# A change to a kernel

A Trainium2 kernel in Tile. Each change is traced through the code before it is run; then its result is given, and at the end why.

## The inputs

From the reference program:

~~~python
D_MODEL = 2048
BATCH = 1
SEQ = 256
DEPTH = 1
HEAD_DIM = 64
Q_BLOCK = 128
A_GROUPS = ((128, 1), (512, 4), (2048, 16))
A_HEADS_PER_GROUP = 4
A_HEADS = A_HEADS_PER_GROUP * len(A_GROUPS)
B_HEADS = 8
B_KV_HEADS = 2
B_WINDOW = 128
C_HEADS = 12
C_KV_HEADS = 2
CMP_BLOCK = 32
CMP_STRIDE = 16
CMP_HIDDEN = 256
SLC_BLOCK = 64
SLC_TOPK = 16
C_WINDOW = 512
N_BRANCHES = 3
D_FF = 5632
RMS_EPS = 1e-6
NEG_INF = -1e30
A_OUT = A_HEADS_PER_GROUP * HEAD_DIM
B_OUT = B_HEADS * HEAD_DIM
C_OUT = C_HEADS * HEAD_DIM
A_QKV_COLS = 3 * A_HEADS * HEAD_DIM
B_Q_COLS = B_HEADS * HEAD_DIM
B_KV_COLS = 2 * B_KV_HEADS * HEAD_DIM
C_Q_COLS = C_HEADS * HEAD_DIM
C_KV_COLS = 6 * C_KV_HEADS * HEAD_DIM
C_GATE_COLS = 3 * C_HEADS
GATE_COLS = N_BRANCHES * D_MODEL
IN_COLS = A_QKV_COLS + B_Q_COLS + B_KV_COLS + C_Q_COLS + C_KV_COLS + C_GATE_COLS + GATE_COLS
kernel_name = 'hybrid_dilated_sink_nsa_macaron'
_drawn_inputs = setup_inputs
def setup_inputs(seed: int = 0) -> dict:
    key = jax.random.key(seed)
    ks = jax.random.split(key, 18)
    f32 = jnp.float32
    def dense(k, shape, fan_in):
        return jax.random.normal(k, shape, f32) * (fan_in ** -0.5)
    def gain(k, shape):
        return 1.0 + 0.05 * jax.random.normal(k, shape, f32)
    return {
        'x': jax.random.normal(ks[0], (BATCH, SEQ, D_MODEL), f32),
        'ffn1_norm': gain(ks[1], (DEPTH, D_MODEL)),
        'ffn1_w_gu': dense(ks[2], (DEPTH, D_MODEL, 2 * D_FF), D_MODEL),
        'ffn1_w_down': dense(ks[3], (DEPTH, D_FF, D_MODEL), D_FF),
        'mix_norm': gain(ks[4], (DEPTH, D_MODEL)),
        'w_in': dense(ks[5], (DEPTH, D_MODEL, IN_COLS), D_MODEL),
        'qk_gain': gain(ks[6], (DEPTH, 3, 2, HEAD_DIM)),
        'sinks': 0.5 * jax.random.normal(ks[7], (DEPTH, B_HEADS), f32),
        'cmp_pos': 0.02 * jax.random.normal(ks[8], (DEPTH, 2, CMP_BLOCK, HEAD_DIM), f32),
        'cmp_w1': dense(ks[9], (DEPTH, 2, CMP_BLOCK * HEAD_DIM, CMP_HIDDEN), CMP_BLOCK * HEAD_DIM),
        'cmp_w2': dense(ks[10], (DEPTH, 2, CMP_HIDDEN, HEAD_DIM), CMP_HIDDEN),
        'w_branch_a': dense(ks[11], (DEPTH, A_OUT, D_MODEL), A_OUT),
        'w_branch_b': dense(ks[12], (DEPTH, B_OUT, D_MODEL), B_OUT),
        'w_branch_c': dense(ks[13], (DEPTH, C_OUT, D_MODEL), C_OUT),
        'w_out': dense(ks[14], (DEPTH, D_MODEL, D_MODEL), D_MODEL),
        'ffn2_norm': gain(ks[15], (DEPTH, D_MODEL)),
        'ffn2_w_gu': dense(ks[16], (DEPTH, D_MODEL, 2 * D_FF), D_MODEL),
        'ffn2_w_down': dense(ks[17], (DEPTH, D_FF, D_MODEL), D_FF),
    }
def setup_inputs(seed=0):
    import zlib
    import numpy as np
    out = dict(_drawn_inputs(seed))
    spreads = {}
    factors = {'qk_gain': 3.224, 'sinks': 33.146, 'cmp_pos': 8.0, 'ffn2_norm': 2.906}
    for name, (base, spread) in spreads.items():
        noise = np.random.default_rng([zlib.crc32(name.encode()), seed]).standard_normal(out[name].shape)
        drawn = base * np.exp(spread * noise) if base else spread * noise
        out[name] = __import__('jax').numpy.asarray(drawn.astype(out[name].dtype))
    for name, factor in factors.items():
        out[name] = (out[name] * factor).astype(out[name].dtype)
    return out
~~~

## The kernel

This version passes the check below. Parts that the changes do not touch are left out, as marked.

~~~python
from contextlib import ExitStack
import numpy as np
import concourse.bass as bass
import concourse.tile as tile
from concourse import mybir
from concourse._compat import with_exitstack
F32 = mybir.dt.float32
F32R = mybir.dt.float32r
I32 = mybir.dt.int32
AF = mybir.ActivationFunctionType
OP = mybir.AluOpType
AX = mybir.AxisListType
T, D, FF = 256, 2048, 5632
KT = D // 128
EPS = 1e-6
BIG = 1e32
HUGE = 3e38
LOAD_KT = 4
SPLIT_KT = 2
RAW_BUFS, SPLIT_BUFS = 3, 4
SPLIT_AHEAD = 3
PACE = 2
C_QKV = 4644
SLOPE12 = [float(s) for s in np.float32(2.0) ** (-8.0 * np.arange(1, 13, dtype=np.float32) / 12)]
SLOPE8 = [float(s) for s in np.float32(2.0) ** (-8.0 * np.arange(1, 9, dtype=np.float32) / 8)]
class Ring:
    def __init__(self, items):
        self.free = list(items)
    def take(self):
        return self.free.pop(0)
    def give(self, item):
        self.free.append(item)
@with_exitstack
def hybrid_trunk_kernel(ctx, tc, x, ffn1_norm, ffn1_w_gu, ffn1_w_down, mix_norm, w_in, qk_gain, sinks, cmp_pos,
# ... lines 35 to 37 left out
    PE, ACT, DVE, POOL = nc.tensor, nc.scalar, nc.vector, nc.gpsimd
    ctx.enter_context(tc.manual_schedule())
    per = ctx.enter_context(tc.tile_pool(name="per", bufs=1))
    psum = ctx.enter_context(tc.tile_pool(name="psum", bufs=1, space=bass.MemoryType.PSUM))
    main = [psum.tile([128, 512], F32, name=f"main{i}") for i in range(4)]
    misc = [psum.tile([128, 512], F32, name=f"misc{i}") for i in range(4)]
    banks = Ring(misc)
    x_sb = per.tile([128, 2, D], F32, name="x_sb")
    xT = per.tile([128, KT, 2, T], F32R, name="xT")
    raws = [per.tile([128, LOAD_KT * 512], F32, name=f"raw{i}") for i in range(RAW_BUFS)]
    his = [per.tile([128, SPLIT_KT * 512], F32R, name=f"hi{i}") for i in range(SPLIT_BUFS)]
    los = [per.tile([128, SPLIT_KT * 512], F32R, name=f"lo{i}") for i in range(SPLIT_BUFS)]
    ident = per.tile([128, 128], F32, name="ident")
    rows = per.tile([128, 128], F32, name="rows")
    cols = per.tile([128, 128], F32, name="cols")
    dump = per.tile([128, 512], F32, name="dump")
    ssq = per.tile([128, 2, 4], F32, name="ssq")
    mhalf = per.tile([128, 16], F32, name="mhalf")
    rstd = {n: per.tile([128, 2], F32, name=f"rstd_{n}") for n in ("ffn1", "mix", "ffn2")}
    GAIN_ROW = {"ffn1": 0, "mix": 16, "ffn2": 32}
    POS_ROW, QK_ROW = 48, 80
    chains = []
    now = [0]
    def spawn(gen, phase, gap):
        chains.append([gen, phase, now[0] + gap])
    def run(phase):
        for c in list(chains):
            if c[1] == phase and c[2] <= now[0]:
                try:
                    c[1], gap = next(c[0])
                    c[2] = now[0] + gap
                    assert gap or c[1] == "pe" != phase
                except StopIteration:
                    chains.remove(c)
    loads, subs = [], []
    def add_load(src, nk, width, parts, ahead=None):
        li = len(loads)
        loads.append((src, nk, width))
        for k0, n, mm, before, after in parts:
            subs.append((li, k0, n, width, mm, before, after))
    def emit_load(li):
        src, nk, width = loads[li]
        nc.sync.dma_start(raws[li % RAW_BUFS][:, :nk * width].rearrange("p (k c) -> p k c", k=nk), src)
    def emit_split(si):
        li, k0, n, width, *_ = subs[si]
        raw = raws[li % RAW_BUFS][:, k0 * width:(k0 + n) * width]
        hi, lo = his[si % SPLIT_BUFS][:, :n * width], los[si % SPLIT_BUFS][:, :n * width]
        ACT.activation(hi, raw, AF.Copy)
        DVE.tensor_tensor(lo, raw, hi.bitcast(F32), op=OP.subtract)
    state = {"loaded": 0, "split": 0}
    def load_upto(n):
        while state["loaded"] < min(n, len(loads)):
            emit_load(state["loaded"])
            state["loaded"] += 1
    def split_upto(n):
        while state["split"] < min(n, len(subs)):
            load_upto(subs[state["split"]][0] + RAW_BUFS)
            emit_split(state["split"])
            state["split"] += 1
    def stream():
        for i, (_, _, nk, width, mm, before, after) in enumerate(subs):
            now[0] = i
            split_upto(i + SPLIT_AHEAD)
            if before:
                before()
            run("pre")
            split_upto(i + SPLIT_AHEAD + 1)
            run("mid")
            mm(his[i % SPLIT_BUFS][:, :nk * width].rearrange("p (k c) -> p k c", k=nk),
               los[i % SPLIT_BUFS][:, :nk * width].rearrange("p (k c) -> p k c", k=nk))
            if after:
                after()
            run("pe")
        while chains:
            now[0] += 1
            for phase in ("pre", "mid", "pe"):
                run(phase)
    chunk_no = [0]
    def add_chunk(w, rows0, nkt, c0, width, lhs, evac, before=None):
        bank = main[2 * (chunk_no[0] % 2):][:2]
        chunk_no[0] += 1
        wv = w[rows0:rows0 + 128 * nkt, c0:c0 + width].rearrange("(k p) c -> p k c", p=128)
        def mm_of(kt0, n):
            def mm(hi, lo):
                for k in range(n):
                    kt = kt0 + k
                    for tb in range(2):
                        o = bank[tb][:, :width]
                        PE.matmul(o, lhs(kt, 0, tb), hi[:, k], start=kt == 0, stop=False)
                        PE.matmul(o, lhs(kt, 0, tb), lo[:, k], start=False, stop=False)
                        PE.matmul(o, lhs(kt, 1, tb), hi[:, k], start=False, stop=kt == nkt - 1)
            return mm
        step = SPLIT_KT if not loads else LOAD_KT
        for l0 in range(0, nkt, step):
            ln = min(step, nkt - l0)
            parts = []
            for s0 in range(0, ln, SPLIT_KT):
                sn = min(SPLIT_KT, ln - s0)
                last = l0 + s0 + sn == nkt
                first = l0 + s0 == 0
                parts.append((s0, sn, mm_of(l0 + s0, sn), before if first else None,
                              (lambda: evac(bank)) if last else None))
            add_load(wv[:, l0:l0 + ln], ln, width, parts)
    def part(t):
        return lambda kt, p, tb: t[:, kt, p, tb * 128:(tb + 1) * 128]
    def part_of(name, st):
        return lambda kt, p, tb: st[name][:, kt, p, tb * 128:(tb + 1) * 128]
    def split_to(dst_hi, dst_lo, src, scale=None):
        if scale is None:
            ACT.activation(dst_hi, src, AF.Copy)
            DVE.tensor_tensor(dst_lo, src, dst_hi.bitcast(F32), op=OP.subtract)
        else:
            ACT.activation(dst_hi, src, AF.Copy, scale=scale)
            DVE.scalar_tensor_tensor(dst_lo, src, scale, dst_hi.bitcast(F32), op0=OP.mult, op1=OP.subtract)
    def x_squares(j):
        for tb in range(2):
            ACT.activation(dump, x_sb[:, tb, 512 * j:512 * (j + 1)], AF.Square, accum_out=ssq[:, tb, j:j + 1])
    def x_rstd(norm):
        r = rstd[norm]
        DVE.tensor_reduce(r, ssq, axis=AX.X, op=OP.add)
        DVE.tensor_scalar(r, r, 1.0 / D, EPS, op0=OP.mult, op1=OP.add)
        POOL.tensor_tensor(r, r, mhalf[:, :2], op=OP.pow)
    def x_prep(norm, j):
        g0 = GAIN_ROW[norm]
        got = []
        for half in range(2):
            while not banks.free:
                yield "pe", 1
            b = banks.take()
            got.append(b)
            bv = b.rearrange("p (k t) -> p k t", k=2)
            for k in range(2):
                kt = 4 * j + 2 * half + k
                for tb in range(2):
                    PE.transpose(bv[:, k, tb * 128:(tb + 1) * 128], x_sb[:, tb, kt * 128:(kt + 1) * 128], ident)
        yield "pre", 1
        for half, b in enumerate(got):
            bv = b.rearrange("p (k t) -> p k t", k=2)
            for k in range(2):
                kt = 4 * j + 2 * half + k
                split_to(xT[:, kt, 0], xT[:, kt, 1], bv[:, k], scale=cols[:, g0 + kt:g0 + kt + 1])
            banks.give(b)
            if half == 0 and now[0] < 0:
                yield "pre", 0
        yield "mid", 1
        x_squares(j)
        if j == 3:
            yield "mid", 1
            x_rstd(norm)
    def add_ffn(norm, w_gu, w_down, done):
        st = {}
        halves = [(0, 6), (6, 11)]
        def open_pools():
            st["ctx"] = es = ExitStack()
            p = es.enter_context(tc.tile_pool(name=f"{norm}_mid", bufs=1, reuse_waits="tile"))
            st["mid"] = p.tile([128, 24, 2, T], F32R, name=f"{norm}_midt")
            st["sg"] = [p.tile([128, 512], F32, name=f"{norm}_sg{i}") for i in range(2)]
            st["sil"] = [p.tile([128, 512], F32, name=f"{norm}_sil{i}") for i in range(4)]
            st["m"] = [p.tile([128, 512], F32, name=f"{norm}_m{i}") for i in range(4)]
        def gate_evac(c):
            def f(bank):
                for tb in range(2):
                    r = rstd[norm][:, tb:tb + 1]
                    ACT.activation(st["sg"][tb], bank[tb], AF.Sigmoid, scale=r)
                    DVE.scalar_tensor_tensor(st["sil"][2 * (c % 2) + tb], bank[tb], r, st["sg"][tb],
                                             op0=OP.mult, op1=OP.mult)
            return f
        def to_mid(c, kt0):
            m = [st["m"][2 * (c % 2) + tb] for tb in range(2)]
            got = []
            for half in range(2):
                while not banks.free:
                    yield "pe", 1
                b = banks.take()
                got.append(b)
                bv = b.rearrange("p (k t) -> p k t", k=2)
                for k in range(2):
                    for tb in range(2):
                        c0 = 128 * (2 * half + k)
                        PE.transpose(bv[:, k, tb * 128:(tb + 1) * 128], m[tb][:, c0:c0 + 128], ident)
            yield "pre", 1
            for half, b in enumerate(got):
                k0 = kt0 + 2 * half
                split_to(st["mid"][:, k0:k0 + 2, 0], st["mid"][:, k0:k0 + 2, 1], b.rearrange("p (k t) -> p k t", k=2))
                banks.give(b)
        def up_evac(c, kt0):
            def f(bank):
                for tb in range(2):
                    DVE.scalar_tensor_tensor(st["m"][2 * (c % 2) + tb], bank[tb], rstd[norm][:, tb:tb + 1],
                                             st["sil"][2 * (c % 2) + tb], op0=OP.mult, op1=OP.mult)
                spawn(to_mid(c, kt0), "pe", 1)
            return f
        def down_evac(j, last):
            def f(bank):
                for tb in range(2):
                    xs = x_sb[:, tb, 512 * j:512 * (j + 1)]
                    DVE.scalar_tensor_tensor(xs, bank[tb], 0.5, xs, op0=OP.mult, op1=OP.add)
                if last:
                    done(j)
                    if j == 3:
                        st["ctx"].close()
            return f
# ... lines 240 to 250 left out
    def late_rows_in():
        for r0, g in ((16, mix_norm), (32, ffn2_norm)):
            nc.scalar.dma_start(rows[r0:r0 + 16, :], g[0].rearrange("(a b) -> a b", b=128))
        nc.scalar.dma_start(rows[48:80, :], cmp_pos[0].rearrange("i (k j) d -> (i k) (j d)", j=2))
        for h in range(2):
            nc.scalar.dma_start(rows[80:86, 64 * h:64 * (h + 1)], qk_gain[0].rearrange("b i d -> (b i) d"))
    def row_cols(r0, r1, c0):
        b = banks.take()
        PE.transpose(b[:, :r1], rows[:r1, :], ident[:r1, :r1])
        DVE.tensor_copy(cols[:, c0:c0 + r1 - r0], b[:, r0:r1])
        banks.give(b)
    def setup():
        jp = dump.bitcast(I32)[:, :128]
        POOL.iota(jp, pattern=[[1, 128]], base=0, channel_multiplier=-1)
        DVE.tensor_scalar(ident, jp, 0.0, None, op0=OP.is_equal)
        POOL.memset(mhalf, -0.5)
        ACT.activation(dump[:, 128:130], mhalf[:, :2], AF.Sigmoid)
    def build_tables():
        p = tab_pool
        mk = lambda name, shape, dt=F32: p.tile(shape, dt, name=name)
        D = mk("tD", [128, 256])
# ... lines 272 to 274 left out
        DVE.tensor_scalar(m0, D, 0.0, None, op0=OP.is_ge)
        def table(dst, dist, mask, tmp):
            DVE.scalar_tensor_tensor(dst, dist, -1.0, mask, op0=OP.mult, op1=OP.mult)
            DVE.tensor_scalar(tmp, mask, -1.0, BIG, op0=OP.add, op1=OP.mult)
            DVE.tensor_tensor(dst, dst, tmp, op=OP.add)
        table(tabs["C"], D, m0, m2)
        yield "mid", 1
        DVE.scalar_tensor_tensor(m1, D, 127.5, m0, op0=OP.is_le, op1=OP.mult)
        table(tabs["B"], D, m1, m2)
        yield "mid", 1
        DVE.scalar_tensor_tensor(m1, D, 128.5, m0, op0=OP.is_le, op1=OP.mult)
# ... lines 286 to 307 left out
        for h in range(8):
            POOL.memset(tabs["q8"][:, h:h + 1], 0.125 / SLOPE8[h])
        DVE.tensor_scalar(tabs["nsink"], tabs["sink"], -1.0, None, op0=OP.mult)
        gq = cols[:, QK_ROW:QK_ROW + 6].rearrange("p (b i) -> p b i", i=2)
        DVE.tensor_tensor(tabs["gain"], gq[:, :, 0], gq[:, :, 1], op=OP.mult)
        es_tab.close()
    def table_tiles():
        tabs["C"] = per.tile([128, 256], F32, name="tabC")
        tabs["B"] = per.tile([128, 256], F32, name="tabB")
        tabs["A"] = per.tile([128, 3, 256], F32, name="tabA")
        tabs["cmp"] = per.tile([128, 2, 2, 2, 16], F32, name="tabcmp")
        tabs["q12"] = per.tile([128, 12], F32, name="tabq12")
        tabs["q8"] = per.tile([128, 8], F32, name="tabq8")
        tabs["sink"] = per.tile([128, 8], F32, name="sink")
        tabs["nsink"] = per.tile([128, 8], F32, name="nsink")
        tabs["gain"] = per.tile([128, 3], F32, name="gain")
        tabs["w2"] = per.tile([128, 2, 2, 64], F32, name="w2")
    def tables_in():
        nc.scalar.dma_start(tabs["sink"], bass.AP(tensor=sinks.tensor, offset=sinks.offset, ap=[[0, 128], [1, 8]]))
        nc.scalar.dma_start(tabs["w2"], cmp_w2[0].rearrange("i (k p) d -> p i k d", p=128))
    def add_mix(done):
        st = {}
        es = {k: ExitStack() for k in ("mix", "c", "ab", "gate", "merge")}
        pool = lambda which, **kw: es[which].enter_context(
            tc.tile_pool(name=f"pool_{which}", bufs=1, reuse_waits="tile", **kw))
        rs = lambda tb: rstd["mix"][:, tb:tb + 1]
        def open_mix():
            p = pool("mix")
            st["oT"] = p.tile([128, 12, 2, T], F32R, name="oT")
            p = pool("c", side="right")
            st["QC"] = p.tile([128, 6, T], F32, name="QC")
            st["KC"] = [p.tile([128, 544], F32, name=f"KC{g}") for g in range(2)]
            st["VC"] = p.tile([128, 2, 2, 128], F32, name="VC")
            st["vcmp"] = p.tile([32, 64], F32, name="vcmp")
            st["cg"] = p.tile([128, 2, 36], F32, name="cg")
            st["XTg"] = p.tile([128, 4, 128], F32, name="XTg")
            st["X"] = p.tile([128, 16, 32], F32, name="Xf")
            st["Xs"] = p.tile([128, 16, 66], F32R, name="Xs")
            st["h1"] = p.tile([32, 2, 256], F32, name="h1")
            st["h1T"] = p.tile([128, 2, 32], F32, name="h1T")
            st["kc"] = p.tile([32, 2, 64], F32, name="kc")
            st["cst"] = p.tile([32, 4], F32, name="cst")
            p = pool("ab")
            st["QA"] = p.tile([128, 6, T], F32, name="QA")
            st["KA"] = p.tile([128, 6, T], F32, name="KA")
            st["VA"] = p.tile([128, 2, 768], F32, name="VA")
            st["QB"] = p.tile([128, 4, T], F32, name="QB")
            st["KB"] = p.tile([128, 2, T], F32, name="KB")
            st["VB"] = p.tile([128, 2, 128], F32, name="VB")
            st["qr"] = Ring([p.tile([128, 2, 384], F32, name=f"qr{i}") for i in range(2)])
            st["ss"] = Ring([p.tile([128, 2, 8], F32, name=f"ss{i}") for i in range(3)])
            st["sb"] = Ring([p.tile([128, 768], F32, name=f"sb{i}") for i in range(2)])
            st["pt"] = Ring([p.tile([128, 6, 128], F32, name=f"pt{i}") for i in range(2)])
            st["ob"] = Ring([p.tile([128, 128], F32, name=f"ob{i}") for i in range(3)])
            st["nm"] = Ring([p.tile([128, 4, 4], F32, name=f"nm{i}") for i in range(4)])
            POOL.memset(st["Xs"].bitcast(F32)[:, :, 64:66], 0.0)
        def raw_of(bank, width):
            qr = st["qr"].take()
            for tb in range(2):
                ACT.activation(qr[:, tb, :width], bank[tb][:, :width], AF.Copy, scale=rs(tb))
            return qr
        def normed(bank, qr, c0, nh, const):
            w = 64 * nh
            ss = st["ss"].take()
            s = ss[:, :, :nh]
            for tb in range(2):
                ACT.activation(bank[tb][:, :w], qr[:, tb, c0:c0 + w], AF.Square)
            yield "mid", 1
            for tb in range(2):
                DVE.tensor_reduce(ss[:, tb, :nh], bank[tb][:, :w].rearrange("p (h d) -> p h d", d=64),
                                  axis=AX.X, op=OP.add)
            DVE.tensor_scalar(s, s, 1.0 / 64, EPS, op0=OP.mult, op1=OP.add)
            POOL.tensor_tensor(s, s, mhalf[:, :2 * nh].rearrange("p (t h) -> p t h", t=2), op=OP.pow)
            for h0, n, row in const:
                POOL.tensor_tensor(ss[:, :, h0:h0 + n], ss[:, :, h0:h0 + n],
                                   row[:, None, :].to_broadcast([128, 2, n]), op=OP.mult)
            yield "mid", 2
            for tb in range(2):
                q = qr[:, tb, c0:c0 + w].rearrange("p (h d) -> p h d", d=64)
                DVE.tensor_tensor(q, q, ss[:, tb, :nh, None].to_broadcast([128, nh, 64]), op=OP.mult)
            st["ss"].give(ss)
            yield "pe", 1
        def normed_transposed(bank, qr, c0, nh, const, jobs, finish):
            yield from normed(bank, qr, c0, nh, const)
            yield from transposed(jobs, finish)
        def transposed(jobs, finish):
            for a in range(0, len(jobs), 2):
                while not banks.free:
                    yield "pe", 1
                b = banks.take()
                bv = b.rearrange("p (k t) -> p k t", k=2)
                pair = jobs[a:a + 2]
                for k, (src, _) in enumerate(pair):
                    for tb in range(2):
                        PE.transpose(bv[:, k, tb * 128:(tb + 1) * 128], src(tb), ident)
                yield "pre", 1
                for k, (_, evac) in enumerate(pair):
                    evac(bv[:, k])
                banks.give(b)
                if a + 2 < len(jobs):
                    yield "pe", 0
            finish()
        ready = {}
        def mark(name):
            ready[name] = ready.get(name, 0) + 1
        def q_evac(name, p0, h0, const):
            def f(bank):
                qr = raw_of(bank, 384)
                jobs = [(lambda tb, i=i: qr[:, tb, 128 * i:128 * (i + 1)],
                         lambda src, i=i: ACT.activation(st["Q" + name][:, p0 + i], src, AF.Copy)) for i in range(3)]
                def fin():
                    st["qr"].give(qr)
                    mark(name)
                spawn(normed_transposed(bank, qr, 0, 6, [(0, 6, const[:, h0:h0 + 6])], jobs, fin), "mid", 1)
            return f
        def ka_evac(p0):
            def f(bank):
                qr = raw_of(bank, 384)
                jobs = [(lambda tb, i=i: qr[:, tb, 128 * i:128 * (i + 1)],
                         lambda src, i=i: ACT.activation(st["KA"][:, p0 + i], src, AF.Copy,
                                                         scale=tabs["gain"][:, 0:1])) for i in range(3)]
                def fin():
                    st["qr"].give(qr)
                    mark("A")
                spawn(normed_transposed(bank, qr, 0, 6, [], jobs, fin), "mid", 1)
            return f
        def va_evac(c0):
            def f(bank):
                for tb in range(2):
                    ACT.activation(st["VA"][:, tb, c0:c0 + 384], bank[tb][:, :384], AF.Copy, scale=rs(tb))
                mark("A")
            return f
        def both_halves(dst, src, gain):
            for g in range(2):
                r = slice(64 * g, 64 * g + 64)
                for h in range(2):
                    d = dst(g)[64 * h:64 * h + 64]
                    if h == g:
                        ACT.activation(d, src[r], AF.Copy, scale=gain[r])
                    else:
                        DVE.tensor_scalar(d, src[r], gain[r], None, op0=OP.mult)
        def b2_evac(bank):
            qr = raw_of(bank, 384)
            for tb in range(2):
                POOL.tensor_copy(st["VB"][:, tb], qr[:, tb, 256:384])
            jobs = [(lambda tb: qr[:, tb, 0:128], lambda src: ACT.activation(st["QB"][:, 3], src, AF.Copy)),
                    (lambda tb: qr[:, tb, 128:256],
                     lambda src: both_halves(lambda g: st["KB"][:, g], src, tabs["gain"][:, 1:2]))]
            def fin():
                st["qr"].give(qr)
                mark("B")
            spawn(normed_transposed(bank, qr, 0, 4, [(0, 2, tabs["q8"][:, 6:8])], jobs, fin), "mid", 1)
        def k_job(qr, c0, off):
            return (lambda tb: qr[:, tb, c0:c0 + 128],
                    lambda src: both_halves(lambda g: st["KC"][g][:, off:off + 256], src, tabs["gain"][:, 2:3]))
        def ckv1_evac(bank):
            qr = raw_of(bank, 384)
            def xt(i):
                def evac(src):
                    for g in range(2):
                        v = src[64 * g:64 * g + 64].rearrange("p (m j) -> p j m", j=2)
                        for j in range(2):
                            d = st["XTg"][64 * j:64 * (j + 1), 2 * i + g]
                            if j == g:
                                ACT.activation(d, v[:, j], AF.Copy)
                            else:
                                DVE.tensor_copy(d, v[:, j])
                return evac
            jobs = [k_job(qr, 256, 32)] + [(lambda tb, i=i: qr[:, tb, 128 * i:128 * (i + 1)], xt(i)) for i in range(2)]
            def fin():
                st["qr"].give(qr)
                make_x(0)
                mark("C")
            spawn(normed_transposed(bank, qr, 256, 2, [], jobs, fin), "mid", 1)
        def make_x(i):
            X, Xs = st["X"], st["Xs"]
            POOL.memset(X, 0.0)
            for g in range(2):
                src = st["XTg"][:, 2 * i + g].rearrange("p (n b) -> p n b", b=8)
                for a in range(2):
                    pos = cols[:, POS_ROW + 16 * i + 8 * a:POS_ROW + 16 * i + 8 * (a + 1)]
                    POOL.tensor_tensor(X[:, 8 * a:8 * (a + 1), 16 * g:16 * g + 15],
                                       src[:, a:a + 15, :].rearrange("p n b -> p b n"),
                                       pos[:, :, None].to_broadcast([128, 8, 15]), op=OP.add)
            ACT.activation(Xs[:, :, 0:32], X, AF.Copy)
            DVE.tensor_tensor(Xs[:, :, 32:64], X, Xs.bitcast(F32)[:, :, 0:32], op=OP.subtract)
        def ckv2_evac(bank):
            for tb in range(2):
                ACT.activation(st["cg"][:, tb], bank[tb][:, 384:420], AF.Sigmoid, scale=rs(tb))
            qr = raw_of(bank, 384)
            for tb in range(2):
                for w in range(2):
                    POOL.tensor_copy(st["VC"][:, w, tb], qr[:, tb, 256 * w:256 * w + 128])
            def fin():
                st["qr"].give(qr)
                mark("C")
            spawn(normed_transposed(bank, qr, 128, 2, [], [k_job(qr, 128, 288)], fin), "mid", 1)
        def add_cmp(i):
            bank = main[2 * (chunk_no[0] % 2):][:2]
            chunk_no[0] += 1
            wv = cmp_w1[0, i].rearrange("(k p) c -> p k c", p=128)
            def mm_of(kt0):
                def mm(hi, lo):
                    for k in range(4):
                        kt = kt0 + k
                        for p, w in enumerate((hi, lo)):
                            PE.matmul(bank[0][:66, :256], st["Xs"][:, kt], w[:, k], start=kt == 0 and p == 0,
                                      stop=kt == 15 and p == 1)
                return mm
            def evac():
                if i == 0:
                    make_x(1)
                spawn(cmp_tail(i, bank), "pre", 1)
            for l0 in (0, 8):
                add_load(wv[:, l0:l0 + 8], 8, 256,
                         [(s, 4, mm_of(l0 + s), None, evac if l0 + s == 12 else None) for s in (0, 4)])
        def cmp_tail(i, bank):
            h, s = st["h1"][:, 0], st["h1"][:, 1]
            ACT.activation(h, bank[0][32:64, :256], AF.Copy)
            DVE.tensor_tensor(h, bank[0][0:32, :256], h, op=OP.add)
            ACT.activation(s, h, AF.Sigmoid)
            DVE.tensor_tensor(h, h, s, op=OP.mult)
            yield "pe", 1
            while not banks.free:
                yield "pe", 1
            b = banks.take()
            for k in range(2):
                PE.transpose(b[:, 32 * k:32 * (k + 1)], h[:, 128 * k:128 * (k + 1)], ident[:32, :32])
            yield "pre", 1
            DVE.tensor_copy(st["h1T"], b[:, :64].rearrange("p (k n) -> p k n", k=2))
            banks.give(b)
            yield "pe", 1
            while not banks.free:
                yield "pe", 1
            b = banks.take()
            for k in range(2):
                PE.matmul(b[:32, :64], st["h1T"][:, k], tabs["w2"][:, i, k], start=k == 0, stop=k == 1)
            yield "pre", 1
            if i == 1:
                DVE.tensor_copy(st["vcmp"], b[:32, :64])
                banks.give(b)
                mark("C")
                return
            kc, c = st["kc"], st["cst"]
            ACT.activation(kc[:, 0], b[:32, :64], AF.Copy)
            banks.give(b)
            ACT.activation(kc[:, 1], kc[:, 0], AF.Square, accum_out=c[:, 0:1])
            DVE.tensor_scalar(c[:, 0:1], c[:, 0:1], 1.0 / 64, EPS, op0=OP.mult, op1=OP.add)
            POOL.tensor_tensor(c[:, 0:1], c[:, 0:1], mhalf[:32, 0:1], op=OP.pow)
            DVE.tensor_scalar(kc[:, 1], kc[:, 0], c[:, 0:1], None, op0=OP.mult)
            DVE.tensor_copy(kc[:, 0], kc[:, 1])
            yield "pe", 1
            while not banks.free:
                yield "pe", 1
            b = banks.take()
            PE.transpose(b[:, :32], kc.rearrange("p a d -> p (a d)"), ident[:32, :32])
            yield "pre", 1
            for g in range(2):
                ACT.activation(st["KC"][g][:, 0:32], b[:, :32], AF.Copy, scale=tabs["gain"][:, 2:3])
            banks.give(b)
            mark("C")
        att = {"S": True, "O": True, "obs": {}}
        left = [12 + 4 + 8]
        S0, S1, O = misc[0], misc[1], misc[2]
        def o_to_oT(ob, blk, qb):
            while not banks.free:
                yield "pe", 1
            b = banks.take()
            PE.transpose(b[:, :128], ob, ident)
            yield "pre", 1
            s = slice(qb * 128, (qb + 1) * 128)
            split_to(st["oT"][:, blk, 0, s], st["oT"][:, blk, 1, s], b[:, :128])
            banks.give(b)
            st["ob"].give(ob)
            left[0] -= 1
        def apply_p(sb, blocks, pv):
            while not (banks.free and att["O"] and st["pt"].free):
                yield "pe", 1
            b = banks.take()
            att["O"] = False
            nb = len(blocks)
            place = [b[:, 128 * i:128 * (i + 1)] if i < 4 else O[:, 128 * (i - 2):128 * (i - 1)] for i in range(nb)]
            for i, (c0, n) in enumerate(blocks):
                PE.transpose(place[i][:n], sb[:, c0:c0 + n], ident)
            st["sb"].give(sb)
            yield "pre", 1
            pt = st["pt"].take()
            full = sum(n == 128 for _, n in blocks)
            for src, i0, n in ((b, 0, min(full, 4)), (O[:, 256:], 4, full - 4)):
                if n > 0:
                    ACT.activation(pt[:, i0:i0 + n], src[:, :128 * n].rearrange("p (k q) -> p k q", q=128), AF.Copy)
            if full < nb:
                DVE.tensor_copy(pt[:32, full], place[full][:32])
            banks.give(b)
            yield "pe", 0
            for i in range(nb):
                pv(pt, i)
            st["pt"].give(pt)
        def head_rows(h):
            return slice(64 * (h % 2), 64 * (h % 2) + 64)
        def get_ob(key):
            if key not in att["obs"]:
                att["obs"][key] = st["ob"].take()
            return att["obs"][key]
        def unit_a(h, qb):
            nk = 128 * (qb + 1)
            while not (att["S"] and st["sb"].free and st["nm"].free):
                yield "pe", 1
            att["S"] = False
            regions = [S0[:, 0:nk], S0[:, nk:2 * nk], (S1 if qb else S0)[:, (0 if qb else 2 * nk):][:, :nk]]
            for g in range(3):
                hd = 4 * g + h
                PE.matmul(regions[g], st["QA"][head_rows(hd), hd // 2, qb * 128:(qb + 1) * 128],
                          st["KA"][head_rows(hd), hd // 2, :nk], start=True, stop=True)
            yield "mid", 1
            sb, nm = st["sb"].take(), st["nm"].take()
            for g in range(3):
                DVE.tensor_tensor_reduce(out=sb[:, g * nk:(g + 1) * nk], in0=regions[g],
                                         in1=tabs["A"][:, g, 256 - nk:], scale=-SLOPE12[4 * g + h],
                                         scalar=HUGE if g == 0 else nm[:, 0, g - 1:g], op0=OP.add, op1=OP.min,
                                         accum_out=nm[:, 0, g:g + 1])
            att["S"] = True
# ... lines 630 to 634 left out
            def pv(pt, k):
                g, kb = divmod(k, qb + 1)
                hd = 4 * g + h
                PE.matmul(O[:, :64], pt[:, k], st["VA"][:, kb, 64 * hd:64 * hd + 64], start=k == 0,
                          stop=k == len(blocks) - 1)
# ... lines 640 to 675 left out
            def pv(pt, k):
                i, kb = divmod(k, qb + 1)
                g = (2 * pr + i) // 4
                PE.matmul(O[:, 64 * i:64 * i + 64], pt[:, k], st["VB"][:, kb, 64 * g:64 * g + 64], start=kb == 0,
                          stop=kb == qb)
# ... lines 681 to 717 left out
            def pv(pt, i):
                c0, n = blocks[i]
                if n == 32:
                    PE.matmul(O[:, 0:64], pt[:32, i], st["vcmp"], start=True, stop=True)
                    return
                w, kb = divmod((c0 - 32) // 128, qb + 1)
                PE.matmul(O[:, 64 + 64 * w:128 + 64 * w], pt[:, i], st["VC"][:, w, kb, 64 * g:64 * g + 64],
                          start=kb == 0, stop=kb == qb)
# ... lines 726 to 740 left out
        def launcher():
            for name, marks, group in units:
                while ready.get(name, 0) < marks:
                    yield "pe", 1
                if name == units[0][0]:
                    for b in (S0, S1, O):
                        while b not in banks.free:
                            yield "pe", 1
                        banks.free.remove(b)
                yield "pe", 1
                for gen in group:
                    spawn(gen, "pe", 1)
                    yield "pe", PACE
            while left[0]:
                yield "pe", 1
            for b in (S0, S1, O):
                banks.give(b)
        def open_gates():
            assert left[0] <= 12
            es["c"].close()
            p = pool("gate", side="right")
            st["g"] = Ring([p.tile([128, 2, 512], F32, name=f"gate{i}") for i in range(6)])
            st["gates"] = {}
        def gate_evac(b, oc, now_sig):
            def f(bank):
                if "g" not in st:
                    open_gates()
                g = st["g"].take()
                st["gates"][b, oc] = g
                for tb in range(2):
                    ACT.activation(g[:, tb], bank[tb], AF.Sigmoid if now_sig else AF.Copy, scale=rs(tb))
            return f
        def branch_before(b, oc, sig):
            def f():
                if "mT" not in st:
                    assert left[0] == 0
                    es["ab"].close()
                    p = pool("merge")
                    st["mT"] = p.tile([128, KT, 2, T], F32R, name="mT")
                    st["mg"] = Ring([p.tile([128, 2, 512], F32, name=f"mg{i}") for i in range(2)])
                if sig:
                    g = st["gates"][b, oc]
                    ACT.activation(g, g, AF.Sigmoid)
            return f
        def to_mT(mg, oc):
            for half in range(2):
                while not banks.free:
                    yield "pe", 1
                bk = banks.take()
                bv = bk.rearrange("p (k t) -> p k t", k=2)
                for k in range(2):
                    for tb in range(2):
                        c0 = 128 * (2 * half + k)
                        PE.transpose(bv[:, k, tb * 128:(tb + 1) * 128], mg[:, tb, c0:c0 + 128], ident)
                if half == 1:
                    st["mg"].give(mg)
                yield "pre", 1
                k0 = 4 * oc + 2 * half
                split_to(st["mT"][:, k0:k0 + 2, 0], st["mT"][:, k0:k0 + 2, 1], bv)
                banks.give(bk)
                if half == 0:
                    yield "pe", 0
        def branch_evac(b, oc):
            def f(bank):
                g = st["gates"].pop((b, oc))
                if b == 0:
                    st["cur"] = st["mg"].take()
                mg = st["cur"]
                for tb in range(2):
                    if b == 0:
                        DVE.tensor_tensor(mg[:, tb], bank[tb], g[:, tb], op=OP.mult)
                    else:
                        DVE.tensor_tensor(g[:, tb], bank[tb], g[:, tb], op=OP.mult)
                        POOL.tensor_tensor(mg[:, tb], mg[:, tb], g[:, tb], op=OP.add)
                st["g"].give(g)
                if b == 2:
                    spawn(to_mT(mg, oc), "pe", 1)
            return f
        def out_evac(j):
            def f(bank):
                for tb in range(2):
                    xs = x_sb[:, tb, 512 * j:512 * (j + 1)]
                    DVE.tensor_tensor(xs, bank[tb], xs, op=OP.add)
                done(j)
                if j == 3:
                    for k in ("merge", "mix", "gate"):
                        es[k].close()
            return f
        W = w_in[0]
        A0, B0, C0, G0 = 0, 2304, 3072, C_QKV
        q12, q8 = tabs["q12"], tabs["q8"]
        def start():
            open_mix()
            spawn(launcher(), "pe", 1)
        def chunk(c0, w, evac, before=None):
            add_chunk(W, 0, KT, c0, w, part(xT), evac, before)
        chunk(C0 + 768, 384, ckv1_evac, start)
        chunk(C0 + 1152, 420, ckv2_evac)
        for i in range(2):
            chunk(C0 + 384 * i, 384, q_evac("C", 3 * i, 6 * i, q12))
            add_cmp(i)
        for i in range(2):
            chunk(A0 + 384 * i, 384, q_evac("A", 3 * i, 6 * i, q12))
        for i in range(2):
            chunk(A0 + 768 + 384 * i, 384, ka_evac(3 * i))
        for i in range(2):
            chunk(A0 + 1536 + 384 * i, 384, va_evac(384 * i))
        chunk(B0, 384, q_evac("B", 0, 0, q8))
        chunk(B0 + 384, 384, b2_evac)
        def gates(oc, now_sig):
            for b in range(3):
                chunk(G0 + D * b + 512 * oc, 512, gate_evac(b, oc, now_sig))
        def branches(oc, sig):
            blk = 0
            for b, (w, nk) in enumerate(((w_branch_a[0], 2), (w_branch_b[0], 4), (w_branch_c[0], 6))):
                add_chunk(w, 0, nk, 512 * oc, 512,
                          lambda kt, p, tb, blk=blk: st["oT"][:, blk + kt, p, tb * 128:(tb + 1) * 128],
                          branch_evac(b, oc), branch_before(b, oc, sig))
                blk += nk
# ... lines 860 to 866 left out
        for j in range(4):
            add_chunk(w_out[0], 0, KT, 512 * j, 512, part_of("mT", st), out_evac(j))
    x2 = x[0].rearrange("(t p) d -> p t d", p=128)
    o2 = out[0].rearrange("(t p) d -> p t d", p=128)
    def load_x(j):
        s = slice(512 * j, 512 * (j + 1))
        nc.sync.dma_start(x_sb[:, :, s], x2[:, :, s])
    def store(j):
        s = slice(512 * j, 512 * (j + 1))
        for tb in range(2):
            nc.sync.dma_start(o2[:, tb, s], x_sb[:, tb, s])
    order = [s for s in ("ffn1", "mix", "ffn2") if s in stages]
    def follow(stage):
        k = order.index(stage)
        if k + 1 < len(order):
            nxt = order[k + 1]
            return lambda j: spawn(x_prep(nxt, j), "pe", 1)
        return store
    if "mix" in stages:
        es_tab = ExitStack()
# ... lines 887 to 907 left out
    next(g)
    chains.append([g, "mid", 0])
    for j in range(1, 4):
        chains.append([gens[j], "pe", 2 * (j - 1)])
    if "mix" in stages:
        def build():
            late_rows_in()
            tables_in()
            yield "pe", 8
            row_cols(16, 86, 16)
            yield "mid", 1
            yield from build_tables()
        tab_pool = es_tab.enter_context(tc.tile_pool(name="tab", bufs=1, side="right", reuse_waits="tile"))
# ... lines 921 to 926 left out
_INS = ['x', 'ffn1_norm', 'ffn1_w_gu', 'ffn1_w_down', 'mix_norm', 'w_in', 'qk_gain', 'sinks', 'cmp_pos', 'cmp_w1',
        'cmp_w2', 'w_branch_a', 'w_branch_b', 'w_branch_c', 'w_out', 'ffn2_norm', 'ffn2_w_gu', 'ffn2_w_down']
_OUTS = [((1, 256, 2048), 'float32')]
def kernel(**inputs):
# ... lines 931 to 933 left out
    arrays, args = {}, []
    for name in _INS:
        a = np.ascontiguousarray(inputs[name])
        arrays[f"in_{name}_dram"] = a
        args.append(nc.dram_tensor(f"in_{name}_dram", a.shape, mybir.dt.from_np(a.dtype), kind="ExternalInput").ap())
    for i, (shape, dtype) in enumerate(_OUTS):
        args.append(nc.dram_tensor(f"out_{i}_dram", shape, mybir.dt.from_np(np.dtype(dtype)),
# ... lines 941 to 946 left out
~~~

## The check

Each version is built for the chip and then run in the instruction-level simulator with its race detector on. The run must end, and the outputs must be finite and agree with the reference within bounds. A version can fail by a data race, a semaphore race, a deadlock, NaN or inf, wrong values, a read of memory that it has not written, or a refusal by the build. The simulator fills memory that was never written with NaN and refuses most reads of bytes that still belong to an earlier tile. Tile gives a tile its slot at its first write; tiles of one tag take their slots in the order in which the code first writes them, while other ready work may be reordered; a deadlock over slots is found when the kernel is built.

## Change 1, to the kernel above

~~~diff
--- before.py
+++ after.py
@@ -70,7 +70,7 @@
                 except StopIteration:
                     chains.remove(c)
     loads, subs = [], []
-    def add_load(src, nk, width, parts, ahead=None):
+    def add_load(src, nk, width, parts):
         li = len(loads)
         loads.append((src, nk, width))
         for k0, n, mm, before, after in parts:
@@ -113,7 +113,7 @@
             for phase in ("pre", "mid", "pe"):
                 run(phase)
     chunk_no = [0]
-    def add_chunk(w, rows0, nkt, c0, width, lhs, evac, before=None):
+    def add_chunk(w, rows0, nkt, c0, width, lhs, evac, before=None, between=()):
         bank = main[2 * (chunk_no[0] % 2):][:2]
         chunk_no[0] += 1
         wv = w[rows0:rows0 + 128 * nkt, c0:c0 + width].rearrange("(k p) c -> p k c", p=128)
@@ -138,6 +138,8 @@
                 parts.append((s0, sn, mm_of(l0 + s0, sn), before if first else None,
                               (lambda: evac(bank)) if last else None))
             add_load(wv[:, l0:l0 + ln], ln, width, parts)
+            for args in between[l0 // step:l0 // step + 1]:
+                add_load(*args)
     def part(t):
         return lambda kt, p, tb: t[:, kt, p, tb * 128:(tb + 1) * 128]
     def part_of(name, st):
@@ -381,7 +383,7 @@
             for h0, n, row in const:
                 POOL.tensor_tensor(ss[:, :, h0:h0 + n], ss[:, :, h0:h0 + n],
                                    row[:, None, :].to_broadcast([128, 2, n]), op=OP.mult)
-            yield "mid", 2
+            yield "mid", 3
             for tb in range(2):
                 q = qr[:, tb, c0:c0 + w].rearrange("p (h d) -> p h d", d=64)
                 DVE.tensor_tensor(q, q, ss[:, tb, :nh, None].to_broadcast([128, nh, 64]), op=OP.mult)
@@ -476,7 +478,7 @@
             jobs = [k_job(qr, 256, 32)] + [(lambda tb, i=i: qr[:, tb, 128 * i:128 * (i + 1)], xt(i)) for i in range(2)]
             def fin():
                 st["qr"].give(qr)
-                make_x(0)
+                spawn(make_x(0), "mid", 1)
                 mark("C")
             spawn(normed_transposed(bank, qr, 256, 2, [], jobs, fin), "mid", 1)
         def make_x(i):
@@ -489,7 +491,9 @@
                     POOL.tensor_tensor(X[:, 8 * a:8 * (a + 1), 16 * g:16 * g + 15],
                                        src[:, a:a + 15, :].rearrange("p n b -> p b n"),
                                        pos[:, :, None].to_broadcast([128, 8, 15]), op=OP.add)
+            yield "mid", 2
             ACT.activation(Xs[:, :, 0:32], X, AF.Copy)
+            yield "mid", 1
             DVE.tensor_tensor(Xs[:, :, 32:64], X, Xs.bitcast(F32)[:, :, 0:32], op=OP.subtract)
         def ckv2_evac(bank):
             for tb in range(2):
@@ -502,30 +506,35 @@
                 st["qr"].give(qr)
                 mark("C")
             spawn(normed_transposed(bank, qr, 128, 2, [], [k_job(qr, 128, 288)], fin), "mid", 1)
-        def add_cmp(i):
-            bank = main[2 * (chunk_no[0] % 2):][:2]
-            chunk_no[0] += 1
+        def cmp_loads(i):
             wv = cmp_w1[0, i].rearrange("(k p) c -> p k c", p=128)
+            got = {}
+            def first():
+                got["b"] = banks.take()
             def mm_of(kt0):
                 def mm(hi, lo):
                     for k in range(4):
                         kt = kt0 + k
                         for p, w in enumerate((hi, lo)):
-                            PE.matmul(bank[0][:66, :256], st["Xs"][:, kt], w[:, k], start=kt == 0 and p == 0,
+                            PE.matmul(got["b"][:66, :256], st["Xs"][:, kt], w[:, k], start=kt == 0 and p == 0,
                                       stop=kt == 15 and p == 1)
                 return mm
             def evac():
                 if i == 0:
-                    make_x(1)
-                spawn(cmp_tail(i, bank), "pre", 1)
-            for l0 in (0, 8):
-                add_load(wv[:, l0:l0 + 8], 8, 256,
-                         [(s, 4, mm_of(l0 + s), None, evac if l0 + s == 12 else None) for s in (0, 4)])
+                    spawn(make_x(1), "mid", 1)
+                spawn(cmp_tail(i, got["b"]), "pre", 1)
+            return [(wv[:, l0:l0 + 8], 8, 256,
+                     [(s, 4, mm_of(l0 + s), first if l0 + s == 0 else None, evac if l0 + s == 12 else None)
+                      for s in (0, 4)]) for l0 in (0, 8)]
         def cmp_tail(i, bank):
             h, s = st["h1"][:, 0], st["h1"][:, 1]
-            ACT.activation(h, bank[0][32:64, :256], AF.Copy)
-            DVE.tensor_tensor(h, bank[0][0:32, :256], h, op=OP.add)
+            ACT.activation(h, bank[32:64, :256], AF.Copy)
+            yield "mid", 1
+            DVE.tensor_tensor(h, bank[0:32, :256], h, op=OP.add)
+            banks.give(bank)
+            yield "mid", 1
             ACT.activation(s, h, AF.Sigmoid)
+            yield "mid", 1
             DVE.tensor_tensor(h, h, s, op=OP.mult)
             yield "pe", 1
             while not banks.free:
@@ -552,8 +561,10 @@
             ACT.activation(kc[:, 0], b[:32, :64], AF.Copy)
             banks.give(b)
             ACT.activation(kc[:, 1], kc[:, 0], AF.Square, accum_out=c[:, 0:1])
+            yield "mid", 1
             DVE.tensor_scalar(c[:, 0:1], c[:, 0:1], 1.0 / 64, EPS, op0=OP.mult, op1=OP.add)
             POOL.tensor_tensor(c[:, 0:1], c[:, 0:1], mhalf[:32, 0:1], op=OP.pow)
+            yield "mid", 1
             DVE.tensor_scalar(kc[:, 1], kc[:, 0], c[:, 0:1], None, op0=OP.mult)
             DVE.tensor_copy(kc[:, 0], kc[:, 1])
             yield "pe", 1
@@ -832,13 +843,12 @@
         def start():
             open_mix()
             spawn(launcher(), "pe", 1)
-        def chunk(c0, w, evac, before=None):
-            add_chunk(W, 0, KT, c0, w, part(xT), evac, before)
+        def chunk(c0, w, evac, before=None, between=()):
+            add_chunk(W, 0, KT, c0, w, part(xT), evac, before, between)
         chunk(C0 + 768, 384, ckv1_evac, start)
         chunk(C0 + 1152, 420, ckv2_evac)
         for i in range(2):
-            chunk(C0 + 384 * i, 384, q_evac("C", 3 * i, 6 * i, q12))
-            add_cmp(i)
+            chunk(C0 + 384 * i, 384, q_evac("C", 3 * i, 6 * i, q12), between=cmp_loads(i))
         for i in range(2):
             chunk(A0 + 384 * i, 384, q_evac("A", 3 * i, 6 * i, q12))
         for i in range(2):
~~~

### Trace

1. The diff, in order.
 - `add_load` loses the unused `ahead`.
 - `add_chunk` gains `between`: after the load at `l0`, entry `l0 // step` goes through `add_load`, so foreign subs land inside a chunk.
 - `normed`: second yield goes from `"mid", 2` to `"mid", 3`.
 - `ckv1_evac.fin`: `make_x(0)` becomes a spawned chain, `"mid", 1`.
 - `make_x` is now a generator with yields before the ACT write of `Xs[:, :, 0:32]` (gap 2) and before the DVE write of `Xs[:, :, 32:64]` (gap 1).
 - `add_cmp` becomes `cmp_loads`: output goes to a bank from `banks` (misc) rather than a `main` pair; `chunk_no` is no longer advanced.
 - `cmp_tail` takes one bank, gives it back after the add, and has more yields.
 - `chunk` forwards `between`; the two query C chunks carry `cmp_loads(i)`.

2. Shapes of the interleaved loads. A cmp load is 8 x 256 = 2048 columns, equal to `LOAD_KT * 512`; a cmp sub is 4 x 256 = 1024, equal to `SPLIT_KT * 512`. Raw, hi and lo buffers hold them. `split_upto` and `load_upto` work by index in `subs`, and the load index rises along it, so the rotation by `li % RAW_BUFS` stays consistent. Nothing wrong in size.

3. Does interleaving harm the accumulation of the chunk? The chunk accumulates in a `main` pair and the cmp product in `got["b"]`, a misc tile. The Trainium skill's PSUM page says `first_mm` clears bits over the written bank, so two open groups are safe in different banks. These are different tiles of 2 KiB, each one whole bank. Closed.

4. Numbering of subs. Count from the first sub of the ckv1 chunk as 0 (`loads` is not empty provided ffn1 came first, so `step` is 4). Sixteen k-tiles give four loads of two subs.
 - ckv1: subs 0 to 7.
 - ckv2: subs 8 to 15.
 - query C 0: 16, 17 from load `l0 = 0`; then `between[0:1]`, the cmp load at 0, as 18, 19; then 20, 21 of `l0 = 4`; cmp load at 8 as 22, 23; then 24 to 27.
 - query C 1: 28, 29; cmp 30, 31; 32, 33; cmp 34, 35; 36 to 39.
 Previously cmp 0 came after the whole query chunk, at 24 to 27.

5. When is `Xs` ready? `stream` sets `now[0] = i`, then runs `before`, "pre", "mid", `mm`, `after`, "pe". The ckv1 chain by hand:
 - now 7, `after`: `raw_of`, `spawn(..., "mid", 1)`, due 8.
 - 8 mid: Squares, `yield "mid", 1`.
 - 9 mid: reduce and pow, `yield "mid", 3`.
 - 12 mid: multiply into `q`, `yield "pe", 1`.
 - 13 pe: first pair of the three jobs transposed (`k_job`, `xt(0)`), `yield "pre", 1`.
 - 14 pre: evacuated; `yield "pe", 0`, so 14 pe transposes `xt(1)`, then `yield "pre", 1`.
 - 15 pre: evacuated, `finish()`: `spawn(make_x(0), "mid", 1)`, due 16.
 - 16 mid: memset of `X` and the position adds, `yield "mid", 2`.
 - 18 mid: `ACT.activation(Xs[:, :, 0:32], X, AF.Copy)`, `yield "mid", 1`.
 - 19 mid: `DVE.tensor_tensor(Xs[:, :, 32:64], ...)`.
 A wait for a free bank would only move these later.

6. When is `Xs` first read? At sub 18, whose `mm` is `mm_of(0)`: `PE.matmul(got["b"][:66, :256], st["Xs"][:, kt], ...)` for kt 0 to 3. It is emitted at now 18, right after `run("mid")`. Its stationary operand is all 66 columns. Columns 0:32 were written in this same step, and 64:66 by the memset in `open_mix`. Columns 32:64 get their first write at now 19.

7. Could something still order the write before that read? The context is `tc.manual_schedule()`, and dependencies follow emission: a later write after an earlier read is a write-after-read, so the DVE instruction is made to wait for the matmul, not the reverse. Earlier writes of 32:64: `open_mix` touches only `[:, :, 64:66]`; `make_x(1)` comes later still. `open_mix` runs in `start` at sub 0 and makes a fresh tile in a newly opened pool, so its bytes are either untouched or an earlier pool's leavings. So 16 matmul passes' worth of low halves begins with four k-tiles (kt 0 to 3, both `hi` and `lo`, eight matmuls) reading unwritten columns.

8. Correction of the count in step 7: the whole product is 16 k-tiles by 2 matmuls; eight of the 32 read early. Sub 19 (kt 4 to 7) is emitted after the 19 mid write and is sound, as are 22 and 23. Output rows 32:64 are the spoiled ones, and `cmp_tail` reads them through `bank[32:64, :256]`.

9. Is the second pass affected? `evac` at sub 23 spawns `make_x(1)`, due 24: X at 24, hi at 26, lo at 27; cmp 1 begins at 30. The overwrite of `Xs` follows the last cmp 0 matmul. Sound.

10. Bank supply. `first` calls `banks.take()` without a test. At 18 the ckv2 chain (evac 15, mid 16, 17, 20) has no bank until 21 pe, and ckv1 returned its own at 15. The launcher's removal of S0, S1, O depends on `units`, which is left out; `open_gates` asserts that at most 12 of the 24 `o_to_oT` counted by `left[0]` remain before "c" closes, which suggests C first, whose marks include both cmp tails. No empty ring shows.

11. `cmp_tail(0)`: 24 pre copies, 25 mid adds and gives the bank, 26, 27, then 28 pe, 29, 30, 31, 32, 33, 34, 35 pre. `cmp_tail(1)` starts at 36, so `h1` and `h1T` are not shared live. `qr`: ckv2 takes at 15 after ckv1 gave at 15 pre; fine with two slots.

12. Weighing. The read of `Xs[:, kt, 32:64]` at sub 18, one step ahead of its write at 19, holds on every schedule, as emission fixes it. The forecast is a read of memory not yet written, or still an earlier tile's; NaN downstream would be its consequence, and is the second choice.

Verdict before the run: it reads memory that it has not written, or goes out of bounds (chance of passing: 4 in 100).

### Result

The version read memory that it had not written, or went out of bounds.

~~~text
RuntimeError: Attempt to read data for sbuf tensor Xs_4406 (id: 62) accessed memory that's partially uninitialized
~~~

## Trying a fix

Steps 5 to 7 found this: `Xs_4406` is `partially uninitialized` because columns 32:64 are first written at 19 mid, after the matmul of sub 18. With the matmul of sub 18 left where it is, the repair must emit both column writes by 18 mid. Cutting the first gap in `make_x` from 2 to 1 does so and keeps its split and the interleaving.

~~~diff
--- before.py
+++ after.py
@@ -492,5 +492,5 @@
                                        src[:, a:a + 15, :].rearrange("p n b -> p b n"),
                                        pos[:, :, None].to_broadcast([128, 8, 15]), op=OP.add)
-            yield "mid", 2
+            yield "mid", 1
             ACT.activation(Xs[:, :, 0:32], X, AF.Copy)
             yield "mid", 1
~~~

`make_x(0)` now emits X at 16, the high half at 17 and the low half at 18 mid, just before the matmul of sub 18. `make_x(1)` ends at 26, before sub 30. No step is spare, so one wait for a bank would bring the fault back; none is seen. The later marks for C also lean on left-out lines through the asserts on `left[0]`, likely with slack. Space is unchanged. Chance of passing: 88 in 100.

The patched version passed the check.

The pass confirms that the one shorter gap cures the fault: both writes of `Xs` now come before the matmul of sub 18, and the interleaving stays (not run on a chip). It gives up one step of the spacing that the change added between filling `X` and the copy, and leaves none spare. By the count, `normed`'s gap put back to 2 would also do; that was not tried. The remark on `left[0]` guessed at left-out lines.

## Why change 1 failed

The rule, from the check, is that a matmul operand must be written in full before it is read.

Before the change, `make_x(0)` ran in one piece inside `fin()`, and cmp 0 came at subs 24 to 27, after the whole query chunk. That distance protected the read, and the change shortened it from both sides.

A chip would be harmed too (not run): the code issues the matmul first, and `cmp_tail` adds rows 32:64 into `h`.

The trace in hindsight. Steps 5 to 7 decided it, and they hold but for one count in step 7. Step 7's "16 matmul passes' worth" was already corrected in step 8 to eight of 32 matmuls. The message fits step 7's claim that dependencies follow emission. Step 10 infers from the assertion in `open_gates`, with `units` left out, that C comes first; these results do not settle that order. `Ring.take` pops while the kernel is being built, so a version that reached the simulator never found an empty ring. That holds for the failing version and for the patched version.

To carry over. When a consumer is moved earlier in a hand-stepped schedule, or its producer is delayed or split by added yields, count the steps and phases to see that each part of the operand is written before the first read of that part.
